# A change to a kernel

A Trainium2 kernel in Tile. Each change is traced through the code before it is run; then its result is given, and at the end why.

## The reference

~~~python
import math
import jax, jax.numpy as jnp
from jax import lax
import numpy as np
D_MODEL = 1024
BATCH = 1
SEQ = 1024
DEPTH = 1
CHUNK = 64
D_MIX = D_MODEL
SB_HEADS = 8
SB_HEAD_DIM = 64
D_SB = SB_HEADS * SB_HEAD_DIM
CONV_GROUPS = 8
D_CONV = D_MIX - D_SB
CONV_WIDTH = 3
D_FF = 2816
Q_BLOCK = 128
EPS = 1e-6
D_IN = 3 * D_SB + 3 * D_CONV
kernel_name = "hybrid_stickbreaking_shortconv_macaron"
def rmsnorm(x, g):
    xf = x.astype(jnp.float32)
    y = xf * lax.rsqrt(jnp.mean(xf * xf, axis=-1, keepdims=True) + EPS)
    return (y * g.astype(jnp.float32)).astype(x.dtype)
def swiglu(h, w_gate, w_up, w_down):
    return (jax.nn.silu(h @ w_gate) * (h @ w_up)) @ w_down
def stick_breaking_attention(q, k, v):
    b, h, s, d = q.shape
    n_blk = s // Q_BLOCK
    scale = 1.0 / math.sqrt(d)
    kf = k.astype(jnp.float32)
    vf = v.astype(jnp.float32)
    key_pos = jnp.arange(s)
    q_blocks = q.reshape(b, h, n_blk, Q_BLOCK, d).transpose(2, 0, 1, 3, 4)
    def one_block(args):
        q_blk, blk = args
        z = jnp.einsum('bhqd,bhkd->bhqk', q_blk.astype(jnp.float32), kf) * scale
        q_pos = blk * Q_BLOCK + jnp.arange(Q_BLOCK)
        strict = key_pos[None, :] < q_pos[:, None]
        log_beta = jax.nn.log_sigmoid(z)
        log_keep = jnp.where(strict, log_beta - z, 0.0)
        later = lax.cumsum(log_keep, axis=3, reverse=True) - log_keep
        a = jnp.where(strict, jnp.exp(log_beta + later), 0.0)
        return jnp.einsum('bhqk,bhkd->bhqd', a, vf)
    out = lax.map(one_block, (q_blocks, jnp.arange(n_blk)))
    return out.transpose(1, 2, 0, 3, 4).reshape(b, h, s, d).astype(q.dtype)
def short_conv_mixer(gate_b, gate_c, u, conv_w, conv_b):
    s = u.shape[1]
    xc = gate_c * u
    pad = jnp.pad(xc, ((0, 0), (CONV_WIDTH - 1, 0), (0, 0)))
    y = conv_b
    for i in range(CONV_WIDTH):
        y = y + pad[:, i:i + s, :] * conv_w[i]
    return gate_b * y
def hybrid_mixer(h, w_in, conv_w, conv_b, sb_out_norm, conv_out_norm, w_out):
    b, s, _ = h.shape
    proj = h @ w_in
    q, k, v, gate_b, gate_c, u = jnp.split(
        proj, [D_SB, 2 * D_SB, 3 * D_SB, 3 * D_SB + D_CONV, 3 * D_SB + 2 * D_CONV], axis=-1)
    def heads(t):
        return t.reshape(b, s, SB_HEADS, SB_HEAD_DIM).transpose(0, 2, 1, 3)
    y_sb = stick_breaking_attention(heads(q), heads(k), heads(v))
    y_sb = y_sb.transpose(0, 2, 1, 3).reshape(b, s, D_SB)
    y_conv = short_conv_mixer(gate_b, gate_c, u, conv_w, conv_b)
    y = jnp.concatenate([rmsnorm(y_sb, sb_out_norm), rmsnorm(y_conv, conv_out_norm)], axis=-1)
    return y @ w_out
def setup_inputs(seed: int = 0) -> dict:
    key = jax.random.key(seed)
    ks = jax.random.split(key, 20)
    def w(k, shape, fan_in):
        return jax.random.normal(k, shape, jnp.float32) * fan_in ** -0.5
    def gain(k, shape):
        return 1.0 + 0.02 * jax.random.normal(k, shape, jnp.float32)
    return {
        "x": jax.random.normal(ks[0], (BATCH, SEQ, D_MODEL), jnp.float32),
        "ffn1_norm": gain(ks[1], (DEPTH, D_MODEL)),
        "ffn1_w_gate": w(ks[2], (DEPTH, D_MODEL, D_FF), D_MODEL),
        "ffn1_w_up": w(ks[3], (DEPTH, D_MODEL, D_FF), D_MODEL),
        "ffn1_w_down": w(ks[4], (DEPTH, D_FF, D_MODEL), D_FF),
        "mix_norm": gain(ks[5], (DEPTH, D_MODEL)),
        "w_in": w(ks[6], (DEPTH, D_MODEL, D_IN), D_MODEL),
        "conv_w": w(ks[7], (DEPTH, CONV_WIDTH, D_CONV), CONV_WIDTH),
        "conv_b": 0.01 * jax.random.normal(ks[8], (DEPTH, D_CONV), jnp.float32),
        "sb_out_norm": gain(ks[9], (DEPTH, D_SB)),
        "conv_out_norm": gain(ks[10], (DEPTH, D_CONV)),
        "w_out": w(ks[11], (DEPTH, D_MIX, D_MODEL), D_MIX),
        "ffn2_norm": gain(ks[12], (DEPTH, D_MODEL)),
        "ffn2_w_gate": w(ks[13], (DEPTH, D_MODEL, D_FF), D_MODEL),
        "ffn2_w_up": w(ks[14], (DEPTH, D_MODEL, D_FF), D_MODEL),
        "ffn2_w_down": w(ks[15], (DEPTH, D_FF, D_MODEL), D_FF),
        "final_norm": gain(ks[16], (D_MODEL,)),
    }
def reference(x, ffn1_norm, ffn1_w_gate, ffn1_w_up, ffn1_w_down, mix_norm, w_in, conv_w, conv_b,
              sb_out_norm, conv_out_norm, w_out, ffn2_norm, ffn2_w_gate, ffn2_w_up, ffn2_w_down,
              final_norm):
    for l in range(DEPTH):
        x = x + 0.5 * swiglu(rmsnorm(x, ffn1_norm[l]), ffn1_w_gate[l], ffn1_w_up[l], ffn1_w_down[l])
        x = x + hybrid_mixer(rmsnorm(x, mix_norm[l]), w_in[l], conv_w[l], conv_b[l],
                             sb_out_norm[l], conv_out_norm[l], w_out[l])
        x = x + 0.5 * swiglu(rmsnorm(x, ffn2_norm[l]), ffn2_w_gate[l], ffn2_w_up[l], ffn2_w_down[l])
    return rmsnorm(x, final_norm)
_drawn_inputs = setup_inputs
def setup_inputs(seed=0):
    import zlib
    import numpy as np
    out = dict(_drawn_inputs(seed))
    spreads = {}
    factors = {'ffn1_norm': 5.002,
     'conv_b': 8.0,
     'sb_out_norm': 5.739,
     'conv_out_norm': 5.721,
     'ffn2_norm': 8.0,
     'final_norm': 2.855}
    for name, (base, spread) in spreads.items():
        noise = np.random.default_rng([zlib.crc32(name.encode()), seed]).standard_normal(out[name].shape)
        drawn = base * np.exp(spread * noise) if base else spread * noise
        out[name] = __import__('jax').numpy.asarray(drawn.astype(out[name].dtype))
    for name, factor in factors.items():
        out[name] = (out[name] * factor).astype(out[name].dtype)
    return out
~~~

## The kernel

This version passes the check below. Parts that the changes do not touch are left out, as marked.

~~~python
import heapq
import math
from contextlib import ExitStack
import concourse.bass as bass
import concourse.tile as tile
from concourse import mybir
from concourse.masks import make_identity
from concourse._compat import with_exitstack
F32 = mybir.dt.float32
F32R = mybir.dt.float32r
AF = mybir.ActivationFunctionType
ALU = mybir.AluOpType
PSUM = bass.MemoryType.PSUM
DRAM = bass.MemoryType.DRAM
P = 128
S = 1024
D = 1024
DFF = 2816
HEADS = 8
HD = 64
DSB = HEADS * HD
DCONV = 512
HALF = 512
EPS = 1e-6
NEG = -1.0e30
EXP_CAP = 2.0**43
STAGES = ((0, 0), (1, 0), (10, 4), (3, 1), (6, 2), (8, 3), (7, 2), (4, 1), (2, 0), (11, 5), (9, 3), (5, 1))
FILL = (0.769, 0.666, 0.641, 0.799)
FIRST, AHEAD = 16, 3
STRETCH = 3
@with_exitstack
def hybrid_block(ctx: ExitStack, tc: tile.TileContext, t: dict):
    nc = tc.nc
    NK = D // P
    NF = DFF // P
    const = ctx.enter_context(tc.tile_pool(name="const", bufs=1))
    sb = ctx.enter_context(tc.tile_pool(name="sb", bufs=1))
    ps = ctx.enter_context(tc.tile_pool(name="ps", bufs=1, space=PSUM))
    dr = ctx.enter_context(tc.tile_pool(name="dr", bufs=1, space=DRAM))
    uid = [0]
    def nm(s):
        uid[0] += 1
        return f"{s}_{uid[0]}"
    def s(dt=F32):
        return sb.tile([P, HALF], dt, name=nm("s"), tag="s", bufs=72)
    def w4(dt=F32R):
        return sb.tile([P, S], dt, name=nm("w"), tag="w", bufs=10)
    def bank():
        return ps.tile([P, HALF], F32, name=nm("ps"), tag="ps", bufs=8)
    def small(shape=(P, 4), dt=F32):
        return sb.tile(list(shape), dt, name=nm("sm"), tag="sm", bufs=16)
    pending, clock, seq = [], [0], [0]
    def after(n, fn, *args):
        seq[0] += 1
        heapq.heappush(pending, (clock[0] + n, seq[0], fn, args))
    def next_event():
        _, _, fn, args = heapq.heappop(pending)
        fn(*args)
    def need(have, key):
        while key not in have:
            next_event()
        return have[key]
    def mm(out, lhs, rhs, **kw):
        nc.tensor.matmul(out, lhs, rhs, **kw)
        clock[0] += 1
        while pending and pending[0][0] <= clock[0]:
            next_event()
    last_silu, last_scaled = [None], [None]
    def behind(inst, earlier):
        tc.add_manual_dep(inst.ins, earlier.ins.name,
                          mybir.DependencyInfo(mybir.DependencyClass.NoSync, mybir.DependencyReason.DATA),
                          reason="order of the queue")
    def f(ap):
        return ap.bitcast(F32)
    def exact(name, fill):
        raw = s()[:, :P]
        fill(raw)
        out = const.tile([P, P], F32R, name=name)
        return out, nc.vector.tensor_copy(out, raw)
    ones_r, _ = exact("ones_r", lambda a: nc.vector.memset(a, 1.0))
    ident_r, ident_done = exact("ident_r", lambda a: make_identity(nc, a))
    ident, ones = f(ident_r), f(ones_r)
    mhalf = const.tile([P, 4], F32, name="mhalf")
    nc.vector.memset(mhalf, -0.5)
    def tri(name, fill_ge, fill_lt):
        raw = s()[:, :P]
        nc.gpsimd.memset(raw, fill_ge)
        nc.gpsimd.affine_select(
            out=raw, in_=raw, compare_op=ALU.is_ge, fill=fill_lt, base=0,
            pattern=[[-1, P]], channel_multiplier=1,
        )
        out = const.tile([P, P], F32R, name=name)
        nc.vector.tensor_copy(out, raw)
        return out
# ... lines 95 to 97 left out
    for name, n in rows:
        part = int(name != "ffn1_norm")
        gcol[name] = part, g0.get(part, 0)
        g0[part] = g0.get(part, 0) + n
    def gains_in(part):
        raw = s()[: g0[part], :P]
        for name, n in rows:
            src = t[name]
            src = src.rearrange("l i (k p) -> (l i k) p", p=P) if name == "conv_w" else src.rearrange(
                "l (k p) -> (l k) p", p=P)
            if gcol[name][0] == part:
                at = gcol[name][1]
                nc.sync.dma_start(out=raw[at : at + n, :], in_=src)
        return raw
    def gains_turn(part, raw):
        n = g0[part]
        gains[part] = const.tile([P, n], F32, name=f"gains{part}")
        gp = bank()
        nc.tensor.transpose(out=gp[:, :n], in_=raw, identity=ident[:n, :n])
        inst = nc.vector.tensor_copy(gains[part], gp[:, :n])
        behind(inst, ident_done)
        return inst
    def gain(name, k):
        part, c = gcol[name]
        return gains[part][:, c + k : c + k + 1]
    def split(hi, lo, x):
        nc.scalar.copy(hi, x)
        nc.vector.tensor_tensor(out=lo, in0=x, in1=f(hi), op=ALU.subtract)
        return hi, lo
    def scaled_split(hi, lo, x, scale):
        last_scaled[0] = nc.scalar.activation(hi, x, AF.Identity, scale=scale)
        nc.vector.scalar_tensor_tensor(out=lo, in0=x, scalar=scale, in1=f(hi), op0=ALU.mult, op1=ALU.subtract)
        return hi, lo
    class Loads:
        def __init__(self):
            self.specs, self.raw = None, []
        def load(self):
            spec = next(self.specs, None)
            if spec is None:
                return
            raw = sb.tile([P, 2 * S], F32, name=nm("raw"), tag="raw", bufs=2)
            for c0, n, view, src in spec:
                nc.sync.dma_start(out=view(raw[:, c0 : c0 + n]), in_=src)
            self.raw.append((raw, max(c0 + n for c0, n, _, _ in spec)))
        def take(self):
            return self.raw.pop(0)
    L = Loads()
    class Stream:
        def __init__(self):
            self.left, self.ready = 0, []
        def prepare(self):
            if self.ready or not self.left:
                return
            self.left -= 1
            raw = L.take()[0][:, :S]
            self.ready.append(split(w4(), w4(), raw))
            L.load()
        def __call__(self, ahead=6):
            self.prepare()
            if ahead is not None:
                after(ahead, self.prepare)
            return self.ready.pop(0)
    W = Stream()
    def mm3(out, lhs, rhs, start, stop, **kw):
        mm(out, lhs[0], rhs[0], start=start, stop=False, **kw)
        yield
        mm(out, lhs[0], rhs[1], start=False, stop=False, **kw)
        yield
        mm(out, lhs[1], rhs[0], start=False, stop=stop, **kw)
        yield
    def wk(w, k):
        return (w[0][:, k * P : (k + 1) * P], w[1][:, k * P : (k + 1) * P])
# ... lines 170 to 182 left out
    def run(gen):
        for _ in gen:
            pass
    def hs(hf):
        return slice(hf * HALF, (hf + 1) * HALF)
    class Rms:
        def __init__(self, ntiles, stretch=1):
            self.stretch = stretch
            self.n, self.left, self.acc, self.res, self.then = ntiles * P, ntiles, None, {}, None
        def add(self, x):
            if self.acc is None:
                self.acc = s()
                nc.scalar.activation(self.acc, x, AF.Square)
            else:
                sq = s()
                nc.scalar.activation(sq, x, AF.Square)
                nc.vector.tensor_tensor(out=self.acc, in0=self.acc, in1=sq, op=ALU.add)
            self.left -= 1
            if not self.left:
                after(10 * self.stretch, self.sums)
        def sums(self):
            st = bank()
            for j in range(4):
                nc.tensor.matmul(st[:, j : j + 1], self.acc[:, j * P : (j + 1) * P], ones[:, 0:1],
                                 start=True, stop=True)
            after(4 * self.stretch, self.columns, st)
        def columns(self, st):
            col = self.res["col"] = rsqrt_mean(st[:, 0:4], 4, self.n)
            after(8 * self.stretch, self.diagonals, col)
        def diagonals(self, col):
# ... lines 213 to 219 left out
            nc.vector.tensor_copy(ch, col)
            nc.vector.tensor_tensor(out=cl, in0=col, in1=f(ch), op=ALU.subtract)
            dh, dl = s(F32R), s(F32R)
            for j in range(4):
# ... lines 224 to 226 left out
            after(8 * self.stretch, self.broadcast, dh, dl)
        def broadcast(self, dh, dl=None):
            o = bank()
            if dl is None:
                nc.tensor.matmul(o, ones, dh, start=True, stop=True)
            else:
                nc.tensor.matmul(o, ones_r, dh, start=True, stop=False)
                nc.tensor.matmul(o, ones_r, dl, start=False, stop=True)
            after(4 * self.stretch, self.rows, o)
        def rows(self, o):
            row = s()
            nc.scalar.copy(row, o)
            self.res["row"] = row
            if self.then:
                self.then(row)
    def rsqrt_mean(sums, n, nfeat):
        v = small()[:, :n]
        nc.vector.tensor_scalar(out=v, in0=sums, scalar1=1.0 / nfeat, scalar2=EPS, op0=ALU.mult, op1=ALU.add)
        r = small()[:, :n]
        nc.gpsimd.tensor_tensor(out=r, in0=v, in1=mhalf[:, :n], op=ALU.pow)
        return r
    def normed(x, g, rms, hi, lo):
        y = s()
        nc.vector.scalar_tensor_tensor(out=y, in0=x, scalar=g, in1=rms, op0=ALU.mult, op1=ALU.mult)
        return split(hi, lo, y)
    class Norm:
        def __init__(self, gname):
            self.gname, self.a, self.x = gname, {}, {}
            self.st = [Rms(NK), Rms(NK)]
        def feed(self, k, hf, src, x, delay=10):
            self.x[k, hf] = x
            self.a[k, hf] = scaled_split(s(F32R), s(F32R), src, gain(self.gname, k))
            after(delay, self.st[hf].add, x)
        def __call__(self, k, hf):
            return self.a[k, hf]
        def col(self, hf):
            return need(self.st[hf].res, "col")
        def row(self, hf):
            return need(self.st[hf].res, "row")
        def rescale(self, k, hf):
            normed(self.x.pop((k, hf)), gain(self.gname, k), self.row(hf), *self.a[k, hf])
    x_tiles = {}
    def xT(d, hf):
        if (d, hf) not in x_tiles:
            x_tiles[d, hf] = s()
        return x_tiles[d, hf]
    w_in, w_out = t["w_in"][0], t["w_out"][0]
    QCOL, KCOL, VCOL, BCOL, CCOL, UCOL = (i * DSB for i in range(6))
    NQ = NF // 2
    FACTORS = ("P2", "P1", "P3", "P6", "P7", "P5", "Q4")
    c_sp = [dr.tile([7, NQ, P, HALF], F32, name=f"c_sp{i}") for i in range(2)]
    UPTO = (2, 3, 3, 3, 5, 6, 6, 6, 8, 9, 9, 9) + (NQ,) * 4
    MADE = (21, 22, 25, 35, 42, 43, 46, 56, 63, 64, 67) + (7 * NQ,) * 5
    TURNS = [(i % 4, UPTO[i - 4] if i > 3 else 0, n) for i, n in enumerate(UPTO)]
    def part(c0, src, **kw):
        n = src.shape[0] // P
        c = src.shape[1]
        return c0, n * c, (lambda a: a.rearrange("p (k c) -> p k c", c=c)), src.rearrange("(k p) c -> p k c", p=P)
    def ffn_weights(i, pre, nstd):
        wg, wu, wd = (t[f"{pre}_w_{n}"][0] for n in ("gate", "up", "down"))
        for m in range(int(i == 0), nstd):
            for w in (wg, wu):
                yield [part(0, w[:, m * P : (m + 1) * P])]
        for m in range(nstd, NF):
            yield [part(j * S, w[:, m * P : (m + 1) * P]) for j, w in enumerate((wg, wu))]
        for j, (g, q0, q1) in enumerate(TURNS):
            if i:
                continue
            n = (q1 - q0) * P
            rows = wd[2 * q0 * P : 2 * q1 * P].rearrange("(k two p) c -> two p k c", two=2, p=P)
            yield [(b * n, n, (lambda a: a.rearrange("p (k c) -> p k c", c=P)),
                    rows[two, :, :, d * P : (d + 1) * P])
                   for b, (two, d) in enumerate(((1, g), (0, g), (1, g + 4), (0, g + 4)))]
        for q in range(NQ * i):
            yield [part(0, wd[2 * q * P : 2 * (q + 1) * P])]
    def mixer_weights():
        def columns(c0):
            return [part(0, w_in[:, c0 : c0 + P])]
        def pairs(p):
            for c0 in (QCOL, KCOL):
                yield columns(c0 + p * P)
        def gates(i):
            for c0 in (CCOL, UCOL):
                yield columns(c0 + i * P)
        for _ in range(2):
            for k in VORDER:
                yield [part(j * DSB, w_in[kk * P : (kk + 1) * P, VCOL : VCOL + DSB]) for j, kk in enumerate(k)]
        yield from pairs(0)
        for i in range(2):
            yield from gates(i)
            yield columns(BCOL + i * P)
            yield from pairs(i + 1)
        yield from gates(2)
        yield from pairs(3)
        yield from gates(3)
        for i in (2, 3):
            yield columns(BCOL + i * P)
        for k0 in (4, 4, 0):
            for c in range(4):
                yield [part(0, w_out[k0 * P : (k0 + 4) * P, c * 2 * P : (c + 1) * 2 * P])]
    VORDER = ((0, 4), (1, 5), (2, 6), (3, 7))
    STD = (3, 3)
    N_MIXER = 8 + 8 + 12 + 12
    def all_weights():
        yield from ffn_weights(0, "ffn1", STD[0])
        yield from mixer_weights()
        yield from ffn_weights(1, "ffn2", STD[1])
    L.specs = all_weights()
    def gated(g, act):
        o = [s(), s()]
        for hf in range(2):
            rms = act.row(hf)
            nc.vector.tensor_tensor(out=o[hf], in0=rms, in1=g[hf], op=ALU.mult)
            nc.scalar.activation(o[hf], o[hf], AF.Silu)
            nc.vector.tensor_tensor(out=o[hf], in0=o[hf], in1=rms, op=ALU.mult)
        return o
    def left(raw, n=HALF, late="P7"):
        a = {}
        def blk(i, m=1):
            return raw[:, i * n : (i + m) * n]
        def pair(dt=F32R):
            return w4(dt)[:, : 2 * n]
        def halves(hi, lo, *names):
            for i, name in enumerate(names):
                a[name] = (hi[:, i * n : (i + 1) * n], lo[:, i * n : (i + 1) * n])
        def two(ap):
            return ap.rearrange("p (n c) -> p n c", c=n)
        yield a
        halves(*split(pair(), pair(), blk(0, 2)), "P2", "P1")
        yield
        y = pair(F32)
        nc.vector.tensor_tensor(out=two(y), in0=two(blk(1, 2)), in1=blk(3).unsqueeze(1).to_broadcast([P, 2, n]),
                                op=ALU.add)
        nc.vector.tensor_tensor(out=blk(3), in0=y[:, :n], in1=blk(2), op=ALU.add)
        nc.vector.tensor_tensor(out=blk(0), in0=blk(3), in1=blk(0), op=ALU.add)
        yield
        def wide():
            hi, lo = pair(), pair()
            split(two(hi), two(lo), two(raw[:, : 4 * n])[:, 0::3])
            halves(hi, lo, "P3", "P6")
        def narrow():
            halves(*split(pair(), pair(), y), "P7", "P5")
        for step in (wide, narrow) if late == "P7" else (narrow, wide):
            step()
            yield
        a["Q4"] = split(s(F32R)[:, :n], s(F32R)[:, :n], blk(2))
        L.load()
        yield
    def left_back(g, q0, q1):
        a = {}
        n = (q1 - q0) * P
        def load(to, i):
            nc.sync.dma_start(out=to.rearrange("p (k c) -> p k c", c=P),
                              in_=c_sp[1][i, q0:q1, :, g * P : (g + 1) * P].rearrange("k p c -> p k c"))
        def begin(i):
            raw = w4(F32)[:, : 2 * n]
            for j in range(2):
                load(raw[:, j * n : (j + 1) * n], i + j)
            return raw
        yield a
        raw = begin(0)
        yield
        for i, after_it in ((0, 4), (4, 2), (2, 6)):
            now = raw
            if after_it < 6:
                raw = begin(after_it)
            else:
                raw = s()[:, :n]
                load(raw, 6)
            parts = split(w4()[:, : 2 * n], w4()[:, : 2 * n], now)
            for j in range(2):
                a[FACTORS[i + j]] = tuple(x[:, j * n : (j + 1) * n] for x in parts)
            yield
        a["Q4"] = split(s(F32R)[:, :n], s(F32R)[:, :n], raw)
        yield
    def right(x, y):
        b = {}
        yield b
        def parts(name, tiles):
            b[name] = [split(s(F32R), s(F32R), a) for a in tiles]
        def comb(out, i, j, op):
            nc.vector.tensor_tensor(out=out, in0=i, in1=j, op=op)
            return out
        def four(k0, hf):
            return [y(k0 + i, hf) for i in range(4)]
        b11 = four(4, 0)
        parts("P1", b11)
        yield
        b21 = four(0, 0)
        parts("P2", b21)
        yield
        b22, b12 = four(0, 1), four(4, 1)
        yield
        t3 = [comb(s(), b22[i], b12[i], ALU.subtract) for i in range(4)]
        parts("P7", t3)
        yield
        t1 = [comb(b11[i], b11[i], b12[i], ALU.subtract) for i in range(4)]
        parts("P5", t1)
        yield
        t2 = [comb(b12[i], t1[i], b22[i], ALU.add) for i in range(4)]
        parts("P6", t2)
        yield
        parts("Q4", [comb(b21[i], t2[i], b21[i], ALU.subtract) for i in range(4)])
        yield
        parts("P3", b22)
        yield
    BANK = {"P1": 0, "P2": 0, "P6": 1, "P7": 2, "Q4": 2, "P5": 3, "P3": 3}
    FEW, ALL = ("P1", "P6", "P2", "P7", "P5", "Q4", "P3"), ("P1", "P2", "P7", "P5", "P6", "Q4", "P3")
    class Blocks:
        def __init__(self, a, b, n):
            self.a, self.b, self.n, self.o, self.done = a, b, n, {}, set()
        def product(self, name):
            i = BANK[name]
            first = i not in self.o
            if first:
                self.o[i] = bank()
            o = self.o[i]
            for k in range(self.n):
                run(mm3(o, wk(self.a[name], k), self.b(name, k), first and k == 0,
                        k == self.n - 1 and name in ("P2", "P6", "Q4", "P3"), skip_group_check=True))
            self.done.add(name)
            return o
        def complete(self, name, *names):
            return name in names and set(names) <= self.done
    class Unit(Blocks):
        def __init__(self, a, b, out):
            super().__init__(a, lambda name, k: b[name][k], 4)
            self.out = out
        def do(self, name):
            o = self.product(name)
            if name == "P1":
                self.p1 = s()
                nc.scalar.copy(self.p1, o)
            if name == "P2":
                self.s0 = s()
                last_silu[0] = nc.scalar.activation(self.s0, o, AF.Silu)
            if name == "P6":
                self.u2 = self.p1
                nc.vector.tensor_tensor(out=self.u2, in0=self.p1, in1=o, op=ALU.subtract)
            if self.complete(name, "P6", "P7"):
                self.u3 = s()
                nc.vector.tensor_tensor(out=self.u3, in0=self.u2, in1=self.o[2], op=ALU.add)
            if self.complete(name, "P6", "P7", "P5"):
                nc.vector.tensor_tensor(out=self.u3, in0=self.u3, in1=self.o[3], op=ALU.add)
            if name == "Q4":
                u = s()
                nc.vector.tensor_tensor(out=u, in0=self.u2, in1=o, op=ALU.add)
                self.store(0, u, self.s0)
            if name == "P3":
                nc.vector.tensor_tensor(out=self.u2, in0=self.u2, in1=o, op=ALU.add)
                last_silu[0] = nc.scalar.activation(self.u2, self.u2, AF.Silu)
                self.store(1, self.u3, self.u2)
        def store(self, hf, u, g):
            nc.vector.scalar_tensor_tensor(out=u, in0=u, scalar=-0.5, in1=g, op0=ALU.mult, op1=ALU.mult)
            self.out(hf, u)
    class Aside:
        def __init__(self, i):
            self.sp, self.op = c_sp[i], ALU.add if i else ALU.subtract
            self.names = (("P1", "P5", "P2", "P3", "P7", "P6", "Q4"), ("P1", "P7", "P2", "Q4", "P5", "P6", "P3"))[i]
            self.raw = 0, 2, 3, (1 if i else None)
            self.even = {}
        def put(self, j, i, x):
            nc.gpsimd.dma_start(out=self.sp[FACTORS.index(self.names[i]), j], in_=x)
        def comb(self, out, x, y, op):
            nc.vector.tensor_tensor(out=out, in0=x, in1=y, op=op)
            return out
        def take(self, m, hf, x):
            j, odd = divmod(m, 2)
            if not odd:
                if not hf:
                    self.e0 = x
                    self.put(j, 0, x)
                else:
                    self.e1 = x
                    self.t1 = self.comb(s(), self.e0, x, self.op)
                    self.put(j, 1, self.t1)
            elif not hf:
                self.o0 = x
                self.put(j, 2, x)
            else:
                self.put(j, 3, x)
                t2 = self.comb(s(), self.t1, x, ALU.add)
                self.put(j, 5, t2)
                t3 = self.comb(self.e1, x, self.e1, self.op)
                self.put(j, 4, t3)
                t4 = self.comb(s(), t2, self.o0, self.op)
                self.put(j, 6, t4)
        def __call__(self, m):
            return lambda hf, x: self.take(m, hf, x)
    def gate_up(i, act, started, nstd):
        out = Aside(i)
        def hidden(m, o, u):
            for hf in range(2):
                nc.vector.scalar_tensor_tensor(out=o[hf], in0=o[hf], scalar=0.5, in1=u[hf], op0=ALU.mult,
                                               op1=ALU.mult)
                out.take(m, hf, o[hf])
        def normed_in_place(k, hf):
            x = act.x[k, hf]
            nc.vector.scalar_tensor_tensor(out=x, in0=x, scalar=gain(act.gname, k), in1=act.row(hf),
                                           op0=ALU.mult, op1=ALU.mult)
            return x
        rights = right(act.x, normed_in_place)
        b = next(rights)
        for m in range(nstd):
            if m == 0 and started:
                continue
            ahead = m == nstd - 1
            g, u = [bank(), bank()], [bank(), bank()]
            run(both(g, W(), NK, act))
            if m == 1 and started:
                hidden(0, gated(started[0], act), started[1])
            o = gated(g, act)
            if ahead:
                next(rights)
            run(both(u, W(), NK, act))
            hidden(m, o, u)
            if ahead:
                next(rights)
                next(rights)
        preps = [left(L.take()[0]) for _ in range(2)]
        units = [Unit(next(p), b, out(nstd + j)) for j, p in enumerate(preps)]
        for p in preps:
            next(p)
        for name in ALL:
            if name not in b:
                next(rights)
            for p in preps:
                next(p, None)
            for u in units:
                u.do(name)
        act.x.clear()
        x_tiles.clear()
        prep = left(L.take()[0])
        a = next(prep)
        run(prep)
        for m in range(nstd + 2, NF):
            unit = Unit(a, b, out(m))
            if m + 1 < NF:
                prep = left(L.take()[0])
                a = next(prep)
            else:
                prep = iter(())
                makers[i] = Prep(i)
                makers[i].begin(0)
            for n, name in enumerate(FEW):
                unit.do(name)
                next(prep, None)
                if i in makers:
                    makers[i].step()
                    makers[i].upto(UPTO[0] * (n + 1))
            run(prep)
        makers[i].end()
    ring, lefts = {}, {}
    ORDER = ("P1", "P7", "P5", "P6", "P2", "Q4", "P3")
    def rights_back(ahead=4):
        todo = [(q, name) for q in range(NQ) for name in ORDER]
        raws = []
        def load():
            q, name = todo[len(raws)]
            raws.append(s())
            nc.sync.dma_start(out=raws[-1], in_=c_sp[0][FACTORS.index(name), q])
        for i, (q, name) in enumerate(todo):
            while len(raws) < min(len(todo), i + ahead):
                load()
            ring.setdefault(q, {})[name] = split(s(F32R), s(F32R), raws[i])
            yield
    def rights_rows():
        def done(name, x):
            b[name] = split(s(F32R), s(F32R), x)
        def comb(out, x, y, op):
            nc.vector.tensor_tensor(out=out, in0=x, in1=y, op=op)
            return out
        for q in range(NQ):
            b = ring[q] = {}
            raw, _ = L.take()
            b11, b12, b21, b22 = (raw[:, i * HALF : (i + 1) * HALF] for i in range(4))
            done("P1", b11)
            comb(b11, b11, b12, ALU.subtract)
            yield
            done("P7", comb(b12, b22, b12, ALU.subtract))
            yield
            done("P5", b11)
            yield
            done("P6", comb(b11, b11, b22, ALU.add))
            yield
            done("P2", b21)
            comb(b21, b11, b21, ALU.subtract)
            yield
            done("Q4", b21)
            yield
            done("P3", b22)
            L.load()
            yield
    class Prep:
        def __init__(self, i):
            self.i, self.made, self.lefts = i, 0, iter(())
            self.rights = rights_rows() if i else rights_back()
        def upto(self, n):
            while self.made < n:
                next(self.rights)
                self.made += 1
        def begin(self, j):
            if j < len(TURNS):
                g, q0, q1 = TURNS[j]
                self.lefts = left_back(g, q0, q1) if self.i else left(L.take()[0], (q1 - q0) * P, "P3")
                lefts[j] = next(self.lefts)
        def step(self):
            next(self.lefts, None)
        def end(self):
            run(self.lefts)
    makers = {}
    class Turn(Blocks):
        kept = {}
        def __init__(self, j, acc, tiles):
            self.g, q0, q1 = TURNS[j]
            super().__init__(lefts[j], lambda name, k: ring[q0 + k][name], q1 - q0)
            self.first, self.last = q0 == 0, q1 == NQ
            self.acc, self.tiles = acc, tiles
        def add(self, i, hf, x):
            nc.gpsimd.dma_start(out=self.acc(self.g + 4 * i, hf), in_=x, accum_op=ALU.add)
        def do(self, name, ready):
            o = self.product(name)
            if name == "P1":
                if self.first:
                    self.kept[self.g] = s()
                    nc.scalar.copy(self.kept[self.g], o)
                else:
                    u = self.kept[self.g]
                    nc.vector.tensor_tensor(out=u, in0=u, in1=o, op=ALU.add)
            if name == "P6":
                u = self.kept[self.g]
                nc.vector.tensor_tensor(out=u, in0=u, in1=o, op=ALU.subtract)
            if self.last:
                self.end(name, o, ready)
                return
            if name == "P2":
                x = s()
                nc.scalar.copy(x, o)
                self.add(0, 0, x)
            if name == "P7":
                self.p7 = s()
                nc.scalar.activation(self.p7, o, AF.Copy, scale=-1.0)
            if name == "P5":
                nc.vector.tensor_tensor(out=self.p7, in0=self.p7, in1=o, op=ALU.subtract)
                self.add(1, 1, self.p7)
            if name == "Q4":
                x = s()
                nc.scalar.activation(x, o, AF.Copy, scale=-1.0)
                self.add(1, 0, x)
            if name == "P3":
                x = s()
                nc.scalar.copy(x, o)
                self.add(0, 1, x)
        def end(self, name, o, ready):
            x = lambda i, hf: self.tiles(self.g + 4 * i, hf)
            def comb(t, y, op):
                nc.vector.tensor_tensor(out=t, in0=t, in1=y, op=op)
            if name == "P6":
                u = self.kept.pop(self.g)
                comb(x(1, 1), u, ALU.subtract)
                ready(self.g + 4, 1)
                comb(x(1, 0), u, ALU.subtract)
                comb(x(0, 1), u, ALU.add)
            if name == "P2":
                comb(x(0, 0), o, ALU.add)
                ready(self.g, 0)
            if name in ("P7", "P5"):
                comb(x(1, 1), o, ALU.subtract)
            if name == "Q4":
                comb(x(1, 0), o, ALU.subtract)
                ready(self.g + 4, 0)
            if name == "P3":
                comb(x(0, 1), o, ALU.add)
                ready(self.g, 1)
    def down(i, acc, tiles, back, ready):
        prep = makers.pop(i)
        for j in range(len(TURNS)):
            k = j + 1
            prep.begin(k)
            if len(TURNS) - 4 <= k < len(TURNS):
                for hf in range(2):
                    back(k % 4, hf)
                    back(k % 4 + 4, hf)
            turn = Turn(j, acc, tiles)
            made = MADE[j - 1] if j else 7 * UPTO[0]
            for n, name in enumerate(ORDER):
                turn.do(name, ready)
                prep.step()
                prep.upto(made + (MADE[j] - made) * (n + 1) // 7)
            prep.end()
        ring.clear()
        lefts.clear()
    x_in = t["x"][0]
    x_sp = [dr.tile([NK, P, S], F32, name=f"x_sp{i}") for i in range(2)]
    act0 = Norm("ffn1_norm")
    xr = {}
    def rows_in(hf, c):
        for j in range(2):
            xr[hf, c, j] = s().rearrange("p (j c) -> p j c", j=2)
            nc.sync.dma_start(out=xr[hf, c, j], in_=x_in[hf * HALF + j * 2 * P : hf * HALF + (j + 1) * 2 * P,
                                                         c * 2 * P : (c + 1) * 2 * P].rearrange("(j p) c -> p j c", p=P))
    def turn(k, hf):
        tp = bank()
        for j in range(4):
            last = nc.tensor.transpose(out=tp[:, j * P : (j + 1) * P],
                                       in_=xr[hf, k // 2, j // 2][:, j % 2, (k % 2) * P : (k % 2 + 1) * P],
                                       identity=ident)
        x = xT(k, hf)
        act0.feed(k, hf, tp, x, 45 if hf else 50)
        (nc.scalar.copy if k % 2 else nc.vector.tensor_copy)(x, tp)
        nc.gpsimd.dma_start(out=x_sp[0][k][:, hs(hf)], in_=x)
        return last
    w0 = [(t[f"ffn1_w_{n}"][0][:, :P], w4(F32), w4(), w4()) for n in ("gate", "up")]
    def w0_in(part):
        for src, raw, _, _ in w0:
            nc.sync.dma_start(out=raw[:, hs(part)].rearrange("p (k c) -> p k c", c=P),
                              in_=src[hs(part)].rearrange("(k p) c -> p k c", p=P))
    def w0_split(i, part):
        _, raw, hi, lo = w0[i]
        inst = nc.scalar.copy(hi[:, hs(part)], raw[:, hs(part)])
        if part:
            behind(inst, last_scaled[0])
        behind(nc.vector.tensor_tensor(out=lo[:, hs(part)], in0=raw[:, hs(part)], in1=f(hi)[:, hs(part)],
                                       op=ALU.subtract), first_done[0])
    first = gains_in(0)
    rows_in(0, 0)
# ... lines 753 to 755 left out
    for hf, c in ((0, 2), (0, 3), (1, 0), (1, 1), (1, 2), (1, 3)):
        rows_in(hf, c)
    L.load()
    L.load()
    others = gains_in(1)
    idle = bank()
    def warm(n, earlier=None):
        for _ in range(n):
            inst = nc.tensor.matmul(idle[:, :P], ones, ones, start=True, stop=True)
            if earlier is not None:
                behind(inst, earlier)
    warm(7)
# ... lines 768 to 774 left out
    warm(2, turn(*turns.pop(0)))
    W.left = 2 * (STD[0] - 1)
    for k in range(NK):
        for o, w in ((g[0], wg), (u[0], wu)):
# ... lines 779 to 791 left out
    def x_back(d, hf):
        nc.sync.dma_start(out=xT(d, hf), in_=x_sp[0][d][:, hs(hf)])
    def to_mixer(d, hf):
        x = xT(d, hf)
        if hf:
            later.append((d, hf, x, x))
        else:
            act1.feed(d, hf, x, x)
        nc.gpsimd.dma_start(out=x_sp[1][d][:, hs(hf)], in_=x)
    later = []
    down(0, lambda d, hf: x_sp[0][d][:, hs(hf)], xT, x_back, to_mixer)
    table_set = nc.scalar.preload_act_table_set("natural_log_exp_and_others")
    behind(table_set, last_silu[0])
# ... lines 805 to 808 left out
    W.left = N_MIXER + 2 * STD[1]
    for hf in range(2):
# ... lines 811 to 834 left out
    y_sp = dr.tile([8, P, S], F32, name="y_sp")
    qk = {}
    def proj(w, hf, o):
        o.append(bank())
        for k in range(NK):
            yield from mm3(o[-1], wk(w, k), act1(k, hf), k == 0, k == NK - 1)
# ... lines 841 to 844 left out
        for hf in range(2):
# ... lines 846 to 856 left out
        for hf in range(2):
# ... lines 858 to 866 left out
    r_sp = dr.tile([NK, P, S], F32, name="r_sp")
    def to_rows(hf, i):
        for j in range(4):
            tp = bank()
            for q in range(4):
                nc.tensor.transpose(out=tp[:, q * P : (q + 1) * P], in_=xT(4 * i + q, hf)[:, j * P : (j + 1) * P],
                                    identity=ident)
            r = s()
            nc.scalar.copy(r, tp)
            nc.gpsimd.dma_start(out=r_sp[4 * hf + j][:, hs(i)], in_=r)
# ... lines 877 to 885 left out
        def scaled(i, rms):
            out = (s(F32R), s(F32R))
            g = gain("conv_out_norm" if k0 else "sb_out_norm", i)
            nc.vector.scalar_tensor_tensor(out=y[i], in0=y[i], scalar=g, in1=rms, op0=ALU.mult, op1=ALU.mult)
            yn[k0 + i, hf] = split(*out, y[i])
        def then(rms):
            for i in range(4):
                after(4 * i * STRETCH, scaled, i, rms)
        st.then = then
        return st
    def x_load(hf):
        for d in range(NK):
            nc.sync.dma_start(out=xT(d, hf), in_=x_sp[1][d][:, hs(hf)])
# ... lines 899 to 916 left out
    def conv_in(i):
# ... lines 918 to 920 left out
        for hf in range(2):
# ... lines 922 to 926 left out
        for hf in range(2):
            o = []
            yield from proj(w, hf, o)
            xc.append(sb.tile([P, HALF + 2], F32, name=nm("xc"), tag="xc", bufs=2))
# ... lines 931 to 939 left out
    def conv_out(w, i, hf):
        o = []
        yield from proj(w, hf, o)
        y = conv_y[i][hf]
        nc.vector.tensor_tensor(out=y, in0=y, in1=o[0], op=ALU.mult)
        if i < 2:
            nc.sync.dma_start(out=y_sp[4 + i][:, hs(hf)], in_=y)
    def conv(i):
        yield from conv_in(i)
        w = W()
        for hf in range(2):
            yield from conv_out(w, i, hf)
# ... lines 952 to 954 left out
        for hf in range(2):
# ... lines 956 to 966 left out
    def last_norm():
        last_y.append(group_norm(0, 1, {3: last_y[0]}))
    last_y = [None]
    def unit(head, hf, b, prev, y):
# ... lines 971 to 977 left out
        def mmu(out, lhs, rhs, start=False, stop=False):
            mm(out, lhs, rhs, start=start, stop=stop, skip_group_check=True)
        def scores():
            kst, qh, ql = qk[head]
            z = u["z"] = bank()
            kb = kst[b // 4][:, b % 4 * P : (b % 4 + 1) * P]
            mmu(z[:, cols], kb, qh[hf][:, cols], start=True)
            if diag:
                mmu(z[:, c0:c1], ident_r, negm)
            mmu(z[:, cols], kb, ql[hf][:, cols], stop=True)
        def exp_z():
            u["s"] = s()
            behind(nc.scalar.activation(u["s"][:, cols], u["z"][:, cols], AF.Exp), table_set)
        def cap():
            sc = u["s"][:, cols]
            nc.vector.tensor_scalar(out=sc, in0=sc, scalar1=EXP_CAP, scalar2=None, op0=ALU.min)
        def log():
            sc = u["s"][:, cols]
            nc.scalar.activation(sc, sc, AF.Ln, bias=1.0)
        def softplus():
            sc = u["s"][:, cols]
            nc.vector.tensor_tensor(out=sc, in0=sc, in1=u["z"][:, cols], op=ALU.max)
        def add_later():
            if prev is not None:
                sc = u["s"][:, c1:]
                nc.vector.tensor_tensor(out=sc, in0=sc, in1=prev["s"][:, c1:], op=ALU.add)
        def sum_hi():
            u["sh"] = s(F32R)
            nc.scalar.copy(u["sh"][:, cols], u["s"][:, cols])
        def sum_lo():
            u["sl"] = s(F32R)
            nc.vector.tensor_tensor(out=u["sl"][:, cols], in0=u["s"][:, cols], in1=f(u["sh"])[:, cols],
                                    op=ALU.subtract)
        def minus_sum():
            z = u["z"]
            if prev is not None:
                mmu(z[:, c1:], ntric, prev["sh"][:, c1:])
                mmu(z[:, c1:], ntric, prev["sl"][:, c1:])
            mmu(z[:, cols], ntri, u["sh"][:, cols])
            mmu(z[:, cols], ntri, u["sl"][:, cols], stop=True)
        def weights():
            u["ah"] = s(F32R)
            nc.scalar.activation(u["ah"][:, cols], u["z"][:, cols], AF.Exp)
            nc.scalar.activation(u["z"][:, cols], u["z"][:, cols], AF.Exp)
        def weights_lo():
            u["al"] = s(F32R)
            nc.vector.tensor_tensor(out=u["al"][:, cols], in0=u["z"][:, cols], in1=f(u["ah"])[:, cols],
                                    op=ALU.subtract)
# ... lines 1026 to 1048 left out
        for head, hf in ((2 * p, 0), (2 * p, 1), (2 * p + 1, 0), (2 * p + 1, 1)) if p < 3 else (
                (6, 0), (7, 0), (6, 1), (7, 1)):
# ... lines 1051 to 1058 left out
    done = 0
    def pump(n):
        nonlocal done
        while n > 0 and done < len(fill):
            if next(fill[done], fill) is fill:
                done += 1
            else:
                n -= 1
# ... lines 1067 to 1094 left out
    def rows_back(tt, hf):
        rows[tt, hf] = s()
        nc.sync.dma_start(out=rows[tt, hf], in_=r_sp[tt][:, hs(hf)])
# ... lines 1098 to 1116 left out
        for hf in range(2):
# ... lines 1118 to 1121 left out
_INS = ["x", "ffn1_norm", "ffn1_w_gate", "ffn1_w_up", "ffn1_w_down", "mix_norm", "w_in", "conv_w", "conv_b",
        "sb_out_norm", "conv_out_norm", "w_out", "ffn2_norm", "ffn2_w_gate", "ffn2_w_up", "ffn2_w_down",
        "final_norm"]
def kernel(**inputs):
# ... lines 1126 to 1132 left out
    for name in _INS:
        a = _np.ascontiguousarray(inputs[name])
        arrays[f"in_{name}"] = a
        t[name] = nc.dram_tensor(f"in_{name}", a.shape, _mybir.dt.from_np(a.dtype), kind="ExternalInput").ap()
    t["out"] = nc.dram_tensor("out_y", (1, S, D), _mybir.dt.float32, kind="ExternalOutput").ap()
# ... lines 1138 to 1142 left out
~~~

## The check

Each version is built for the chip and then run in the instruction-level simulator with its race detector on. The run must end, and the outputs must be finite and agree with the reference within bounds. A version can fail by a data race, a semaphore race, a deadlock, NaN or inf, wrong values, a read of memory that it has not written, or a refusal by the build. The simulator fills memory that was never written with NaN and refuses most reads of bytes that still belong to an earlier tile. Tile gives a tile its slot at its first write; tiles of one tag take their slots in the order in which the code first writes them, while other ready work may be reordered; a deadlock over slots is found when the kernel is built.

## Change 1, to the kernel above

~~~diff
--- before.py
+++ after.py
@@ -275,6 +275,7 @@
     NQ = NF // 2
     FACTORS = ("P2", "P1", "P3", "P6", "P7", "P5", "Q4")
     c_sp = [dr.tile([7, NQ, P, HALF], F32, name=f"c_sp{i}") for i in range(2)]
+    l_sp = dr.tile([4, 4, P, NQ, P], F32, name="l_sp")
     UPTO = (2, 3, 3, 3, 5, 6, 6, 6, 8, 9, 9, 9) + (NQ,) * 4
     MADE = (21, 22, 25, 35, 42, 43, 46, 56, 63, 64, 67) + (7 * NQ,) * 5
     TURNS = [(i % 4, UPTO[i - 4] if i > 3 else 0, n) for i, n in enumerate(UPTO)]
@@ -290,15 +291,15 @@
         for m in range(nstd, NF):
             yield [part(j * S, w[:, m * P : (m + 1) * P]) for j, w in enumerate((wg, wu))]
         for j, (g, q0, q1) in enumerate(TURNS):
+            n = (q1 - q0) * P
             if i:
+                yield [(b * n, n, (lambda a: a.rearrange("p (k c) -> p k c", c=P)), l_sp[b, g, :, q0:q1, :])
+                       for b in range(4)]
                 continue
-            n = (q1 - q0) * P
             rows = wd[2 * q0 * P : 2 * q1 * P].rearrange("(k two p) c -> two p k c", two=2, p=P)
             yield [(b * n, n, (lambda a: a.rearrange("p (k c) -> p k c", c=P)),
                     rows[two, :, :, d * P : (d + 1) * P])
                    for b, (two, d) in enumerate(((1, g), (0, g), (1, g + 4), (0, g + 4)))]
-        for q in range(NQ * i):
-            yield [part(0, wd[2 * q * P : 2 * (q + 1) * P])]
     def mixer_weights():
         def columns(c0):
             return [part(0, w_in[:, c0 : c0 + P])]
@@ -372,33 +373,6 @@
         a["Q4"] = split(s(F32R)[:, :n], s(F32R)[:, :n], blk(2))
         L.load()
         yield
-    def left_back(g, q0, q1):
-        a = {}
-        n = (q1 - q0) * P
-        def load(to, i):
-            nc.sync.dma_start(out=to.rearrange("p (k c) -> p k c", c=P),
-                              in_=c_sp[1][i, q0:q1, :, g * P : (g + 1) * P].rearrange("k p c -> p k c"))
-        def begin(i):
-            raw = w4(F32)[:, : 2 * n]
-            for j in range(2):
-                load(raw[:, j * n : (j + 1) * n], i + j)
-            return raw
-        yield a
-        raw = begin(0)
-        yield
-        for i, after_it in ((0, 4), (4, 2), (2, 6)):
-            now = raw
-            if after_it < 6:
-                raw = begin(after_it)
-            else:
-                raw = s()[:, :n]
-                load(raw, 6)
-            parts = split(w4()[:, : 2 * n], w4()[:, : 2 * n], now)
-            for j in range(2):
-                a[FACTORS[i + j]] = tuple(x[:, j * n : (j + 1) * n] for x in parts)
-            yield
-        a["Q4"] = split(s(F32R)[:, :n], s(F32R)[:, :n], raw)
-        yield
     def right(x, y):
         b = {}
         yield b
@@ -479,26 +453,47 @@
         def store(self, hf, u, g):
             nc.vector.scalar_tensor_tensor(out=u, in0=u, scalar=-0.5, in1=g, op0=ALU.mult, op1=ALU.mult)
             self.out(hf, u)
+    wd2 = t["ffn2_w_down"][0]
     class Aside:
         def __init__(self, i):
-            self.sp, self.op = c_sp[i], ALU.add if i else ALU.subtract
-            self.names = (("P1", "P5", "P2", "P3", "P7", "P6", "Q4"), ("P1", "P7", "P2", "Q4", "P5", "P6", "P3"))[i]
-            self.raw = 0, 2, 3, (1 if i else None)
-            self.even = {}
+            self.part = i
+            self.names = ("P1", "P5", "P2", "P3", "P7", "P6", "Q4")
         def put(self, j, i, x):
-            nc.gpsimd.dma_start(out=self.sp[FACTORS.index(self.names[i]), j], in_=x)
+            nc.gpsimd.dma_start(out=c_sp[self.part][FACTORS.index(self.names[i]), j], in_=x)
         def comb(self, out, x, y, op):
             nc.vector.tensor_tensor(out=out, in0=x, in1=y, op=op)
             return out
+        def weights(self, j):
+            if not self.part or j >= NQ:
+                return
+            self.w = [s() for _ in range(4)]
+            for i in range(4):
+                nc.sync.dma_start(out=self.w[i], in_=wd2[(2 * j + i // 2) * P : (2 * j + i // 2 + 1) * P, hs(i % 2)])
+        def differences(self, j):
+            if not self.part or j >= NQ:
+                return
+            b11, b12, b21, b22 = self.w
+            t1 = self.comb(b11, b11, b12, ALU.subtract)
+            self.put(j, 1, t1)
+            t3 = self.comb(b12, b22, b12, ALU.subtract)
+            self.put(j, 4, t3)
+            t2 = self.comb(b22, t1, b22, ALU.add)
+            self.put(j, 5, t2)
+            t4 = self.comb(b21, t2, b21, ALU.subtract)
+            self.put(j, 6, t4)
         def take(self, m, hf, x):
             j, odd = divmod(m, 2)
+            if self.part:
+                nc.gpsimd.dma_start(out=l_sp[2 * hf + 1 - odd, :, :, j, :].rearrange("g p c -> p g c"),
+                                    in_=x.rearrange("p (g c) -> p g c", c=P))
+                return
             if not odd:
                 if not hf:
                     self.e0 = x
                     self.put(j, 0, x)
                 else:
                     self.e1 = x
-                    self.t1 = self.comb(s(), self.e0, x, self.op)
+                    self.t1 = self.comb(s(), self.e0, x, ALU.subtract)
                     self.put(j, 1, self.t1)
             elif not hf:
                 self.o0 = x
@@ -507,9 +502,9 @@
                 self.put(j, 3, x)
                 t2 = self.comb(s(), self.t1, x, ALU.add)
                 self.put(j, 5, t2)
-                t3 = self.comb(self.e1, x, self.e1, self.op)
+                t3 = self.comb(self.e1, x, self.e1, ALU.subtract)
                 self.put(j, 4, t3)
-                t4 = self.comb(s(), t2, self.o0, self.op)
+                t4 = self.comb(s(), t2, self.o0, ALU.subtract)
                 self.put(j, 6, t4)
         def __call__(self, m):
             return lambda hf, x: self.take(m, hf, x)
@@ -568,9 +563,15 @@
                 prep = iter(())
                 makers[i] = Prep(i)
                 makers[i].begin(0)
+            pair = (m - nstd - 2) * NQ // (NF - nstd - 4)
+            odd = pair == (m - nstd - 1) * NQ // (NF - nstd - 4)
             for n, name in enumerate(FEW):
                 unit.do(name)
                 next(prep, None)
+                if n == 0 and not odd:
+                    out.weights(pair)
+                if n == 5 and not odd:
+                    out.differences(pair)
                 if i in makers:
                     makers[i].step()
                     makers[i].upto(UPTO[0] * (n + 1))
@@ -578,49 +579,26 @@
         makers[i].end()
     ring, lefts = {}, {}
     ORDER = ("P1", "P7", "P5", "P6", "P2", "Q4", "P3")
-    def rights_back(ahead=4):
+    def rights_back(part, ahead=4):
         todo = [(q, name) for q in range(NQ) for name in ORDER]
         raws = []
         def load():
             q, name = todo[len(raws)]
             raws.append(s())
-            nc.sync.dma_start(out=raws[-1], in_=c_sp[0][FACTORS.index(name), q])
+            src = c_sp[part][FACTORS.index(name), q]
+            if part and name in ("P1", "P2", "P3"):
+                m = 2 * q + int(name != "P1")
+                src = wd2[m * P : (m + 1) * P, hs(int(name == "P3"))]
+            nc.sync.dma_start(out=raws[-1], in_=src)
         for i, (q, name) in enumerate(todo):
             while len(raws) < min(len(todo), i + ahead):
                 load()
             ring.setdefault(q, {})[name] = split(s(F32R), s(F32R), raws[i])
             yield
-    def rights_rows():
-        def done(name, x):
-            b[name] = split(s(F32R), s(F32R), x)
-        def comb(out, x, y, op):
-            nc.vector.tensor_tensor(out=out, in0=x, in1=y, op=op)
-            return out
-        for q in range(NQ):
-            b = ring[q] = {}
-            raw, _ = L.take()
-            b11, b12, b21, b22 = (raw[:, i * HALF : (i + 1) * HALF] for i in range(4))
-            done("P1", b11)
-            comb(b11, b11, b12, ALU.subtract)
-            yield
-            done("P7", comb(b12, b22, b12, ALU.subtract))
-            yield
-            done("P5", b11)
-            yield
-            done("P6", comb(b11, b11, b22, ALU.add))
-            yield
-            done("P2", b21)
-            comb(b21, b11, b21, ALU.subtract)
-            yield
-            done("Q4", b21)
-            yield
-            done("P3", b22)
-            L.load()
-            yield
     class Prep:
         def __init__(self, i):
             self.i, self.made, self.lefts = i, 0, iter(())
-            self.rights = rights_rows() if i else rights_back()
+            self.rights = rights_back(i)
         def upto(self, n):
             while self.made < n:
                 next(self.rights)
@@ -628,7 +606,7 @@
         def begin(self, j):
             if j < len(TURNS):
                 g, q0, q1 = TURNS[j]
-                self.lefts = left_back(g, q0, q1) if self.i else left(L.take()[0], (q1 - q0) * P, "P3")
+                self.lefts = left(L.take()[0], (q1 - q0) * P, "P3")
                 lefts[j] = next(self.lefts)
         def step(self):
             next(self.lefts, None)
~~~

### Trace

**Step 1. The hunks in order.**
- Setup: new DRAM tile `l_sp` of [4, 4, P, NQ, P], with NQ = 11.
- `ffn_weights`: for i = 1, sixteen turn specs read `l_sp`, and eleven row specs of `wd` go. Tag "raw", 2 slots.
- `left_back` is removed, with its "w" raws and one "s" raw per turn.
- `Aside`: `weights` and `differences` read `wd2` into four "s" tiles and write `c_sp[1]`. `take` writes `l_sp` when `part` is 1. The `op` attribute becomes a fixed subtract.
- `gate_up`: `pair` and `odd` pick the units that call these methods.
- `rights_back(part)` serves both halves, and `rights_rows` goes.
- `Prep`: `left(L.take()[0], ..., "P3")` for both.

**Step 2. Does `l_sp` hold the blocks where `left` expects them?** For i = 0 the block order is `((1, g), (0, g), (1, g + 4), (0, g + 4))`: odd row tile low half, even low, odd high, even high. The write uses `l_sp[2 * hf + 1 - odd, :, :, j, :]`. With m = 0 it goes to b = 1 for hf 0 and b = 3 for hf 1. With m = 1 it goes to b = 0 and b = 2. m = 21 gives j = 10, odd, again b = 0 and 2. That is the same order. Group g takes columns g·128 of a 512-wide half, so the output row tile is g + 4·half, as `self.g + 4 * i` assumes.

Shapes: the written view is [4, P, P] turned to [P, 4, P], and `x` of [P, 512] becomes [P, 4, 128]. On the SBUF side the partition remains dim 0, as the Trainium skill's DMA page requires, and runs are 512 bytes. The read is [P, q1−q0, P], matching the view.

**Step 3. Does `left` give the factors that the old `Aside(1)` stored?** Call the blocks e0 = blk(1), e1 = blk(3), o0 = blk(0), o1 = blk(2). Old: P1 = e0, P7 = e0+e1, P2 = o0, Q4 = o1, P5 = o1+e1, P6 = e0+e1+o1, P3 = P6+o0. New: `blk(0, 2)` gives P2 and P1. y holds e0+e1 and o1+e1, which become P7 and P5. blk(3) becomes P6, and blk(0) becomes P6+o0. `[:, 0::3]` names blocks 0 and 3 "P3" and "P6". Q4 is blk(2), which nothing overwrote. All seven agree.

**Step 4. Right factors.** `self.w[i]` loads row tile 2j + i//2, half i%2, so b11, b12, b21, b22 unpack rightly. Differences: b11−b12 to names[1] = P5; b22−b12 to names[4] = P7; P5+b22 to names[5] = P6; P6−b21 to names[6] = Q4. `rights_rows` computed the same four. The third line overwrites b22 only after t3 has read it, and t4 overwrites b21 last. The in-place operations have fully equal input and output, not a shifted overlap.

`rights_back(1)` takes P1 from row 2q half 0, P2 from 2q+1 half 0, and P3 from 2q+1 half 1: b11, b21 and b22. Slots P1, P2, P3 of `c_sp[1]` stay unwritten. Are they read? `if part and name in ("P1", "P2", "P3")` replaces the source before the DMA, so they are not.

**Step 5. Is every pair computed once, and before its read?** NF − nstd − 4 = 15. With idx = m − 5, pair = 11·idx//15: 0,0,1,2,2,3,4,5,5,6,7,8,8,9,10,11,11 for idx 0 to 16. A unit runs when the next value differs: idx 1 (0), 2 (1), 4 (2), 5 (3), 6 (4), 8 (5), 9, 10, 12 (8), 13 (9), 14 (10). Index 15 skips, and at 16 `j >= NQ` returns. Each of 0 to 10 is met once, the last at m = 19. `weights` comes at n = 0 and `differences` at n = 5 of the same unit, so `self.w` belongs to that pair. The first `rights_back` load is issued in m = 21. The writes to `c_sp[1]` precede it in the code, and the DRAM tile lets Tile order them with semaphores.

**Step 6. Could the prefetch read `l_sp` before its write is issued?** This is the serious question, since two raws are kept ahead. Each `left` takes one and ends with `L.load()`. With m = 20 and m = 21 in hand, the end of left(20), inside unit 19, issues turn 0's load: g = 0, q 0:2, needing m 0 to 3. Those were written at the standard columns (0, 1, 2) and the paired units (3, 4). Left(21) ends inside unit 20 and loads turn 1, q 0:3, needing m ≤ 5: written in unit 5. Turn 0's own `left` ends in unit 21 and loads turn 2, q 0:3. Its five steps after the first yield fit the seven `makers[i].step()` calls. Turn 3 is loaded within `down`, after all of m ≤ 21; so is turn 11's q 6:9, and the last turn's 9:11. No load runs ahead of its writers in the code.

**Step 7. Count and widths of the raw stream.** Sixteen specs and sixteen `begin` takes (k = 16 returns at once). n is at most 3·128 = 384, so four blocks take 1536 of 2048 columns. A "w" pair takes 768 of 1024. The old eleven row specs had their takes only in `rights_rows`, which is removed with them.

**Step 8. Slots of tag "w".** `left` takes 7 tiles a turn, against 9 in `left_back`. The sequence gate_up, then turns, is now the one that i = 0 already runs, with the same product order and "P3" late. Demand on ten slots falls.

**Step 9. Slots of tag "s", 72.** In the unit loop b holds 7·4·2 = 56. A unit writes p1, s0, u3 and u: 4. The old aside held e1, t1, o0, t2, t4 across units; the new one holds 4 weight tiles within a unit, plus x tiles awaiting their DMA. 56 + 4 + 4 leaves eight for these, and they free as the writes land. In unit 21 no weights are loaded; `rights_back` makes 4 split tiles per product while b releases 8, with up to four raws ahead.

In `down`, after turn 2, 25 factors make 50 tiles; four `kept`, up to four Q4 tiles and four raws make 62, leaving ten for turn temporaries. i = 0 has the same load. Whatever else the left-out lines keep in "s" during ffn2 is unseen; the old version had fewer raws there, so this margin is the least certain.

**Step 10. Queues and removed waits.** The new `l_sp` write is on the GpSimd queue, the reads on SP. Completion order between them is not queue order; the DMA page asks for a semaphore, which Tile supplies from the recorded access to the `dr` tile. VectorE operands of `comb` are SBUF F32 at partition 0, so no quadrant mismatch and no PSUM. The removed blocks carried no explicit wait. For i = 0 `ALU.subtract` equals the old `self.op`, and its names tuple is the same.

**Step 11. Weighing.** No index, sign or order fault was found. The riskiest new access is the early turn-0 read of `l_sp`, closed by `L.load()` at the end of left(20) with q 0:2 long written. The residual doubt is "s" occupancy under unseen residents. The forecast is a pass.

Verdict before the run: it passes the check (chance of passing: 83 in 100).

### Result

The version passed the check. It also gave the right result on a Trainium2 chip.

## Why change 1 passed

A near version produced NaN or inf:

~~~text
NonfiniteError: c_sp1_80 has 65536 nan elements, 100%
~~~

From that version to this one:

~~~diff
--- before.py
+++ after.py
@@ -564,5 +564,6 @@
                 makers[i] = Prep(i)
                 makers[i].begin(0)
-            pair, odd = divmod(m - nstd - 2, 2)
+            pair = (m - nstd - 2) * NQ // (NF - nstd - 4)
+            odd = pair == (m - nstd - 1) * NQ // (NF - nstd - 4)
             for n, name in enumerate(FEW):
                 unit.do(name)
~~~

The place most easily broken is the schedule that fills `c_sp[1]` before `rights_back(1)` reads it. `Aside.differences` is now the only writer of P5, P7, P6 and Q4, and NQ = 11 pairs must be covered by the 17 units m = 5 to 21. The line `pair = (m - nstd - 2) * NQ // (NF - nstd - 4)`, with `odd` comparing it with the next unit's value, runs pairs 0 to 10 once each, pair 10 at m = 19. The first load comes at m = 21. P1, P2 and P3 stay unwritten in `c_sp[1]`, but their source is replaced by `wd2`.

The near version's `divmod(m - nstd - 2, 2)` acts only on even offsets 0 to 16, nine units, so pairs 0 to 8. Pairs 9 and 10 were never stored, yet `todo` asks for them. The message reports 65536 NaN elements in `c_sp1_80`, which is 128 × 512, one whole factor block. The first such read in `ORDER` is likely P7 of q = 9, as P1 comes from `wd2`; the message does not name the pair.

The deciding rule comes from the code: every block that is read back needs a store. The message shows what a missing store gives. The simulator pass and the correct chip run are both reported.

The trace in hindsight. The forecast was right. Step 5 decided it: its list of 17 `pair` values, eleven active pairs and last pair at m = 19 recount correctly, and it closes the near version's fault. Step 4 closes the unwritten P1, P2 and P3.

Step 9 is false in "the old aside held e1, t1, o0, t2, t4 across units". Only `e1` and `t1` were carried from the even unit to the odd one; `o0`, `t2` and `t4` were made and used inside the odd unit. Its "56 + 4 + 4 leaves eight" is also short: `a["Q4"] = split(s(F32R)[:, :n], s(F32R)[:, :n], blk(2))` in `left` takes two "s" tiles per unit, and from n = 4 the next unit's two exist beside the current two, so by that count four slots remain, not eight.

Step 9 left the "s" occupancy partly open, since other residents are in left-out lines. The result settles that the build found no deadlock over those 72 slots. The trace named no second fault.

To carry over. When work over a fixed number of pairs is spread over a different number of loop trips, list which index each trip handles and check that every index read back later is stored once, before its first read.
